# A change to a kernel

A Trainium2 kernel in raw Bass. Each change is traced through the code before it is run; then its result is given, and at the end why.

## The inputs

From the reference program:

~~~python
D_MODEL = 2048
BATCH = 1
SEQ = 256
DEPTH = 1
DEC_BATCH = 8
DEC_SEQ = 4
PAST_LEN = 2048
PAGE_SIZE = 128
N_HEADS = 16
N_KV_HEADS = 4
HEAD_DIM = 64
Q_GROUP = N_HEADS // N_KV_HEADS
ATTN_WIDTH = N_HEADS * HEAD_DIM
KV_WIDTH = N_KV_HEADS * HEAD_DIM
WINDOW = 128
ATTN_BLOCK = 128
ROPE_THETA = 10000.0
POOL_WINDOWS = (2, 4, 8, 16)
N_POOL_GROUPS = 4
POOL_WIDTH = D_MODEL // 2
POOL_GROUP = POOL_WIDTH // N_POOL_GROUPS
POOL_OUT_GROUP = D_MODEL // N_POOL_GROUPS
POOL_HIST = max(POOL_WINDOWS) - 1
IN_WIDTH = ATTN_WIDTH + 2 * KV_WIDTH + POOL_WIDTH + 2 * D_MODEL
PEER_HEADS = 8
N_KEYS = 128
N_EXPERTS = N_KEYS * N_KEYS
D_KEY = 256
HALF_KEY = D_KEY // 2
PEER_TOPK = 16
PEER_CHUNK = 128
ALPHA = (2.0 * DEPTH) ** 0.25
BETA = (8.0 * DEPTH) ** -0.25
LN_EPS = 1e-5
NEG_INF = -1e30
kernel_name = 'hybrid_pool_swa_peer_decode_step'
_drawn_inputs = setup_inputs
def setup_inputs(seed: int = 0) -> dict:
    key = jax.random.key(seed)
    ks = jax.random.split(key, 24)
    f32 = jnp.float32
    buf = min(WINDOW, PAST_LEN)
    nrm = lambda k, shape, scale: jax.random.normal(k, shape, f32) * scale
    return {
        'x_prompt': nrm(ks[0], (BATCH, SEQ, D_MODEL), 1.0),
        'x_sample': nrm(ks[1], (DEC_BATCH, DEC_SEQ, D_MODEL), 1.0),
        'cache_k': nrm(ks[2], (DEC_BATCH, buf, N_KV_HEADS, HEAD_DIM), 1.0),
        'cache_v': nrm(ks[3], (DEC_BATCH, buf, N_KV_HEADS, HEAD_DIM), 1.0),
        'state_pool': nrm(ks[4], (DEC_BATCH, POOL_HIST, POOL_WIDTH), 1.0),
        'w_in': nrm(ks[5], (D_MODEL, IN_WIDTH), D_MODEL ** -0.5),
        'b_in': nrm(ks[6], (IN_WIDTH,), 0.02),
        'attn_sinks': nrm(ks[7], (N_HEADS,), 0.5),
        'w_attn_br': nrm(ks[8], (ATTN_WIDTH, D_MODEL), ATTN_WIDTH ** -0.5),
        'w_pool': nrm(ks[9], (N_POOL_GROUPS, POOL_GROUP, POOL_OUT_GROUP), POOL_GROUP ** -0.5),
        'pool_scale': 1.0 + nrm(ks[10], (N_POOL_GROUPS, POOL_OUT_GROUP), 0.1),
        'w_out': nrm(ks[11], (D_MODEL, D_MODEL), BETA * D_MODEL ** -0.5),
        'ln1_g': 1.0 + nrm(ks[12], (D_MODEL,), 0.02),
        'ln1_b': nrm(ks[13], (D_MODEL,), 0.02),
        'w_query': nrm(ks[14], (D_MODEL, PEER_HEADS * D_KEY), D_MODEL ** -0.5),
        'sub_keys': nrm(ks[15], (PEER_HEADS, 2, N_KEYS, HALF_KEY), HALF_KEY ** -0.5),
        'peer_u': nrm(ks[16], (N_EXPERTS, D_MODEL), D_MODEL ** -0.5),
        'peer_v': nrm(ks[17], (N_EXPERTS, D_MODEL), BETA),
        'ln2_g': 1.0 + nrm(ks[18], (D_MODEL,), 0.02),
        'ln2_b': nrm(ks[19], (D_MODEL,), 0.02),
    }
def setup_inputs(seed=0):
    import zlib
    import numpy as np
    out = dict(_drawn_inputs(seed))
    spreads = {}
    factors = {'b_in': 2.763, 'attn_sinks': 8.0, 'ln2_g': 2.841, 'ln2_b': 2.912}
    for name, (base, spread) in spreads.items():
        noise = np.random.default_rng([zlib.crc32(name.encode()), seed]).standard_normal(out[name].shape)
        drawn = base * np.exp(spread * noise) if base else spread * noise
        out[name] = __import__('jax').numpy.asarray(drawn.astype(out[name].dtype))
    for name, factor in factors.items():
        out[name] = (out[name] * factor).astype(out[name].dtype)
    return out
~~~

## The kernel

This version passes the check below. Parts that the changes do not touch are left out, as marked.

~~~python
from contextlib import ExitStack
import numpy as np
import concourse.bass as bass
from concourse import mybir
F32 = mybir.dt.float32
F32R = mybir.dt.float32r
U32 = mybir.dt.uint32
ALU = mybir.AluOpType
ACT = mybir.ActivationFunctionType
AX_X = mybir.AxisListType.X
P = 128
D = 2048
# ... lines 13 to 15 left out
T = SEQ + NS
# ... lines 17 to 21 left out
PW = D // 2
# ... lines 23 to 27 left out
NEG = -1e30
SCALE = HD ** -0.5
KT = D // P
# ... lines 31 to 37 left out
_u = _o = 0
for _name, (_n, _k) in PHASES.items():
    UNIT0[_name], OUT0[_name] = _u, _o
    _u += _n
    _o += _n * _k
UNITS = _u
BLOCKS = 16
ACT_EV0 = {"u": 0, "kv": 8, "q": 12, "gates": 20, "query": 52, "peer_u": 68}
DVE_EV0 = {"pool": 0, "attn": 16, "out": 32, "peer_v": 48}
# ... lines 47 to 54 stand in the diff
TG = TOKS * 8
H_FIRST = 2
def h_pair(l):
    e = 2 * (l - H_FIRST)
    return range(e, e + 2) if 0 <= e < D // P else ()
FIRST_UNITS = 4
PIECES = 8
W8 = KT * P // PIECES
ROT = (0, 1, 3, 4)
# ... lines 64 to 67 left out
for _name, _n in (("ident", 128), ("cos", T), ("sin", T), ("mask", 2 * WIN), ("smask", WIN + 4 * NS),
# ... lines 69 to 74 left out
for _name, _n in (("b_in", 52), ("scale", 16), ("sink", 16), ("ssink", 4), ("g1", 16), ("b1", 16),
                  ("g2", 16), ("b2", 16)):
# ... lines 77 to 79 left out
def const_table():
# ... lines 81 to 83 left out
    put("ident", np.eye(P))
# ... lines 85 to 91 left out
    put("mask", np.where((j <= WIN + i) & (j > i), 0.0, NEG))
# ... lines 93 to 97 left out
    put("smask", np.concatenate([np.where(j > i, 0.0, NEG),
                                 np.where((new // DS == b) & (new % DS <= i), 0.0, NEG)], 1))
# ... lines 100 to 103 left out
class Tally:
    def __init__(self, sem):
        self.sem, self.base, self.k = sem, 0, 0
    def inc(self, instruction):
        instruction.then_inc(self.sem, 1)
# ... lines 109 to 116 left out
def layer(nc, xT, w_in, w_pool, w_attn, w_out, w_query, keysT, peer_u, peer_v, vecs, consts,
          kcT, vc, stT, k_nat, st_nat,
          yT, kT, vT, uT, us, k_shift, v_shift, st_shift):
    ctx = ExitStack()
    with ctx:
        def sb(name, shape, dt=F32):
            return ctx.enter_context(nc.sbuf_tensor(name, shape, dt))
        def sem(name):
            return ctx.enter_context(nc.semaphore(name))
# ... lines 126 to 130 left out
        R = sb("R", [P, KT, T])
# ... lines 132 to 136 left out
        ones = sb("ones", [P, P])
# ... lines 138 to 160 left out
        GG, o_front = carve(0, 32, T)
# ... lines 162 to 172 left out
        SIN = GG[:, 20:24, :].rearrange("p a t -> p (a t)").rearrange("p (a n) -> p a n", a=8)
        UOUT = GG[:, 30, 0:8 * NS]
        HOUT = GG[:, 31, 0:8 * HIST]
# ... lines 176 to 193 left out
        SQ = GG[:, 26:28, :]
        SUMF, SQF, FIRST, VAR, RS0 = (GG[:, n, :] for n in (22, 23, 24, 25, 28))
# ... lines 196 to 212 left out
        MEAN, o = carve(o, T)
# ... lines 214 to 219 left out
        ps = ctx.enter_context(nc.psum_tensor("ps", [P, 8, 512], F32))
        SB4 = ps[:, 2:6, :]
        SE = ps[:, 2:4, 0:2 * (WIN + NS)]
        TB = ps[:, 6, :]
        OB = ps[:, 7, :]
        SUM, SUMSQ = ps[:, 2, 0:T], ps[:, 5, 0:T]
        LNP = (OB[:, 0:T], ps[:, 2, 0:T])
        TMP, RSTD = ps[:, 5, 0:T], TB[:, 0:T]
# ... lines 228 to 233 stand in the diff
        def C(name):
            return cst[:, CONST[name][0]:CONST[name][1]]
        def V(name):
            return vec[:, VEC[name][0]:VEC[name][1]]
        loaded = [sem(f"half_loaded_{n}") for n in range(4)]
        hi_ready, lo_ready = sem("hi_ready"), sem("lo_ready")
        outs_done = sem("outs_done")
        ev_act, ev_dve = sem("evicted_by_act"), sem("evicted_by_dve")
        x_loaded = [sem(f"x_loaded_{n}") for n in range(8)]
        w_loaded = [[sem(f"first_w_loaded_{q}_{u}") for u in range(FIRST_UNITS)] for q in range(PIECES)]
        w0_hi, w0_lo = sem("first_w_hi"), sem("first_w_lo")
        vec_in = sem("vec_in")
        x_hi, x_lo = sem("x_hi_ready"), sem("x_lo_ready")
        consts_in, keys_cached, values_cached, sinks_in, state_in, keys_in, x_again = (
            sem(n) for n in ("consts_in", "keys_cached", "values_cached", "sinks_in", "state_in", "keys_in", "x_again"))
        d_split, k_rope, q_rope = sem("pooled_split"), sem("k_rotated"), sem("q_rotated")
        q_side = sem("sample_q_side_by_side")
        dve = sem("dve_order")
        v_turned, v_copied = sem("v_turned"), sem("v_copied")
        s_scores = sem("s_scores")
        s_sm, s_exp, s_prob = sem("s_shifted"), sem("s_exp"), sem("s_probs")
        s_pt, s_ptc, s_pv, s_oh, s_ol = (sem(n) for n in (
            "s_probs_turned", "s_probs_copied", "s_pv", "s_o_hi", "s_o_lo"))
        h_q, h_scores, h_sm, h_exp, h_prob = (sem(n) for n in (
            "h_q_staged", "h_scores", "h_shifted", "h_exp", "h_probs"))
        h_pt, h_ptc, h_pv, h_oh, h_ol = (sem(n) for n in (
# ... lines 260 to 267 stand in the diff
        gr_hi, gr_lo, gb_hi, gb_lo = (sem(n) for n in ("gr_hi", "gr_lo", "g_b_hi", "g_b_lo"))
        q_normed = sem("query_normed")
        sc_ev = sem("key_scores_copied")
        r_pe, r_exp_in, r_exp, r_idx = (sem(n) for n in (
            "route_pe", "route_shifted", "route_exp", "route_choices"))
        oh_ready, g_ev, g_stored = sem("onehots_ready"), sem("gates_evicted"), sem("gates_stored")
        a_stored = [sem("gelu_stored_0"), sem("gelu_stored_1")]
        blk_in = [sem("block_in_0"), sem("block_in_1")]
        act_ready, y_init = sem("gated_ready"), sem("y_init")
        stored, u_stored, kv_stored = sem("outputs_stored"), sem("u_stored"), sem("kv_stored")
        ones_set = sem("ones_set")
        u_rows, state_set = sem("u_rows_gathered"), sem("pool_state_set")
# ... lines 280 to 282 left out
        def bc(ap, axis, n):
            a = ap.unsqueeze(axis)
            shape = list(a.shape)
            shape[axis] = n
            return a.broadcast_to(shape)
        def block_piece(sp, b, s, n, i=None):
# ... lines 289 to 294 left out
            if n == 0 and i is not None:
                sp.wait_ge(act_ready, 8 * (2 * i + s + 1))
                for m in range(2):
                    sp.wait_ge(a_stored[m], 16 * (2 * i + s + 3) + 1)
            sp.dma_start(dst, src).then_inc(blk_in[s], 16)
        def gate_bank(j, t):
            return ps[:, 2 + 2 * (j % 2) + t // 2, 256 * (t % 2):256 * (t % 2) + 256].rearrange(
# ... lines 302 to 309 left out
        def tile_shifted(engine, n, e):
            if e < 4:
                engine.wait_ge(shifted, 4 * n + e + 1)
            else:
                engine.wait_ge(ev_dve, NORM_EV0[n] + e + 1)
        def norm_first(ve, own, link, n, take, scale):
            marks, done = {}, NORM_EV0[n]
            def centre(e):
                ve.wait_ge(ev_dve, done + e + 1)
                ve.scalar_tensor_tensor(out=R[:, e, :], in0=TB[:, 0:T], scalar=-float(KT // 2), in1=R[:, e, :],
                                        op0=ALU.mult, op1=ALU.add).then_inc(shifted, 1)
            def centre_ahead(e):
                marks[e] = own.inc(ve.scalar_tensor_tensor(
                    out=R[:, e, :], in0=TB[:, 0:T], scalar=-float(KT // 2) / scale, in1=R[:, e, :],
                    op0=ALU.mult, op1=ALU.add))
            def add_sum(e):
                tile_shifted(ve, n, e)
                if e == 0:
                    marks["sum"] = own.inc(ve.tensor_copy(SUM, R[:, e, :]))
                    return
                ve.wait_ge(dve, marks["sum"])
                if e < KT - 2:
                    marks["sum"] = own.inc(ve.tensor_tensor(SUM, SUM, R[:, e, :], ALU.add))
                else:
                    ve.tensor_tensor(SUMF, SUM, R[:, e, :], ALU.add).then_inc(ln_dve, 1)
            def add_square(e):
                ve.wait_ge(squared, KT * n + e + 1)
                if e == 0:
                    ve.tensor_copy(SUMSQ, SQ[:, 0]).then_inc(sq_added, 1)
                    return
                ve.wait_ge(sq_added, (KT - 2) * n + e)
                if e < KT - 2:
                    ve.tensor_tensor(SUMSQ, SUMSQ, SQ[:, e % 2], ALU.add).then_inc(sq_added, 1)
                else:
                    ve.tensor_tensor(SQF, SUMSQ, SQ[:, e % 2], ALU.add).then_inc(ln_dve, 1)
            def low(e):
                if n == 0:
                    ve.wait_ge(gr_hi, e + 1)
                    ve.scalar_tensor_tensor(out=bl[:, e, 0:T], in0=R[:, e, :], scalar=V("g1")[:, e:e + 1],
                                            in1=bh[:, e, 0:T].bitcast(F32), op0=ALU.mult, op1=ALU.subtract)\
# ... lines 350 to 356 left out
            ve.tensor_tensor(FIRST, R[:, 0, :], R[:, 1, :], ALU.add).then_inc(ln_dve, 1)
            for e in range(2, 4):
                take(e)
            ve.wait_ge(ln_pe, 3 * n + 1)
            for e in range(4):
                centre(e)
            for e in range(4, KT):
                if e > 6:
                    finish(e - 1)
                centre_ahead(e)
                ve.wait_ge(dve, marks[e])
                take(e)
                for f in {4: (0, 1), 5: (2, 3), 6: (4, 5)}.get(e, ()):
                    finish(f)
# ... lines 371 to 376 stand in the diff
                act.wait_ge(sq_added, (KT - 2) * n + e - 1)
            act.activation(SQ[:, e % 2], R[:, e, :], ACT.Square).then_inc(squared, 1)
            if n == 0:
                act.activation(bh[:, e, 0:T], R[:, e, :], ACT.Copy, scale=V("g1")[:, e:e + 1]).then_inc(gr_hi, 1)
        def norm_stats(ve, link):
            ve.wait_ge(ln_pe, 2)
            ve.tensor_copy(MEAN, LNP[0]).then_inc(ln_mean, 1)
            ve.wait_ge(ln_mean, 1)
            link(ve.tensor_tensor(VAR, LNP[0], MEAN, ALU.mult))
            ve.wait_ge(ln_pe, 3)
            ve.scalar_tensor_tensor(out=TMP, in0=LNP[1], scalar=EPS, in1=VAR, op0=ALU.add, op1=ALU.subtract)\
                .then_inc(ln_var, 1)
            ve.wait_ge(ln_sqrt, 1)
            link(ve.reciprocal(RSTD, VAR))
            link(ve.tensor_copy(RS0, RSTD))
            link(ve.tensor_tensor(VAR, RSTD, RS0, ALU.mult))
# ... lines 393 to 412 stand in the diff
            ve.wait_ge(ln_sqrt, 2)
            link(ve.reciprocal(RP, dev))
            link(ve.tensor_tensor(w, RP, var, ALU.mult))
# ... lines 416 to 439 stand in the diff
        def norm_c(pe, n):
            pe.wait_ge(ln_dve, 3 * n + 1)
            pe.matmul(TB[:, 0:T], ones[:, :], FIRST, start=True, stop=True).then_inc(ln_pe, 1)
        def norm_sums(pe):
            pe.wait_ge(ln_dve, 2)
            pe.matmul(LNP[0], ones[:, :], SUMF, start=True, stop=False)
            tile_shifted(pe, 0, KT - 1)
            pe.matmul(LNP[0], ones[:, :], R[:, KT - 1, :], start=False, stop=True).then_inc(ln_pe, 1)
            pe.wait_ge(ln_dve, 3)
            pe.matmul(LNP[1], ones[:, :], SQF, start=True, stop=False)
            pe.wait_ge(squared, KT)
            pe.matmul(LNP[1], ones[:, :], SQ[:, (KT - 1) % 2], start=False, stop=True).then_inc(ln_pe, 1)
        def last_sums(pe):
            def columns(k, a, start):
                for c in range(3):
# ... lines 455 to 473 stand in the diff
                out = HO[c][r, P * (g // 2):P * (g // 2) + P]
                for kb, pr in enumerate(probs):
                    last = pe.matmul(out, VN[:, kb, g * HD:g * HD + HD], pr[:, g, :],
                                     start=(kb == 0), stop=(kb == len(probs) - 1))
            return last
        @block.sync
        def _(sp):
            head_sinks = bc(vecs[0, VEC["sink"][0]:VEC["sink"][1]], 1, DS)
            def load(src, u0, i, j):
                for h in range(2):
                    sp.wait_ge(lo_ready, 2 * (u0 + j) + h - 3 + i * 4)
                    sp.dma_start(raw[:, j % 2, h * HU:h * HU + HU], src[:, h * HU:h * HU + HU])\
                        .then_inc(loaded[2 * (j % 2) + h], 16)
            def stream(src, u0, n, first=0):
                with sp.Fori(0, n // 2) as i:
                    for j in range(2):
                        load(src[first + 2 * i + j], u0, i, j)
            for q in range(PIECES):
                x, s = slice(2 * q, 2 * q + 2), slice(W8 * q, W8 * q + W8)
                sp.dma_start(R[:, x, :], xT[:, x, :]).then_inc(x_loaded[q], 16)
                for u in range(FIRST_UNITS):
                    sp.dma_start(first_w(u, raw, RAW2)[:, s], w_in[u, :, s]).then_inc(w_loaded[q][u], 16)
            sp.dma_start(vec[:, :], vecs).then_inc(vec_in, 16)
            for u in (4, 5):
                for h in range(2):
                    sp.wait_ge(w0_lo, FIRST_UNITS * (4 * h + 3) + u - 3)
                    sp.dma_start(raw[:, u % 2, h * HU:h * HU + HU], w_in[u, :, h * HU:h * HU + HU])\
                        .then_inc(loaded[2 * (u % 2) + h], 16)
            sp.dma_start(cst[:, :], consts).then_inc(consts_in, 16)
            sp.dma_start(SIN, stT).then_inc(state_in, 16)
            stream(w_in, 6, 18, first=6)
            sp.wait_ge(d_split, PG)
            sp.wait_ge(u_stored, 32)
            sp.wait_ge(q_rope, 2)
            sp.dma_start(KC[:, :, :, 0:WIN], kcT).then_inc(keys_cached, 16)
            sp.dma_start(VC, vc).then_inc(values_cached, 16)
            for odd in range(2):
                sp.dma_start(SS[64 * odd:64 * odd + 64, 0:1], head_sinks, allow_slow_non_contiguous=True)\
                    .then_inc(sinks_in, 16)
            stream(w_in, 24, 28, first=24)
# ... lines 514 to 516 left out
            sp.wait_ge(h_pv, 2 * QG)
            sp.wait_ge(kv_stored, 32)
            sp.dma_start(R[:, :, :], xT).then_inc(x_again, 16)
            stream(w_out, UNIT0["out"], 8)
            sp.wait_ge(ev_dve, DVE_EV0["attn"] + KT)
            sp.dma_start(SK, keysT).then_inc(keys_in, 16)
            stream(w_out, UNIT0["out"] + 8, 8, first=8)
            stream(w_query, UNIT0["query"], 16)
            stream(peer_u, UNIT0["peer_u"], (BLOCKS - 1) * 8)
            sp.wait_ge(g_stored, 64 * WITH + 65)
            for n in range(2):
                sp.wait_ge(a_stored[n], 33)
            for j in range(8):
                load(peer_u[(BLOCKS - 1) * 8 + j], UNIT0["peer_u"] + (BLOCKS - 1) * 8, 0, j)
                block_piece(sp, j // 4, j // 4, j % 4)
            with sp.Fori(0, BLOCKS // 2 - 1) as i:
                for s in range(2):
                    for j in range(8):
                        load(peer_v[16 * i + 8 * s + j], UNIT0["peer_v"] + 8 * s, 8 * i, j)
# ... lines 536 to 548 stand in the diff
                pool.wait_ge(hi_ready, mark)
                s = slice(h * HU, h * HU + HU)
                pool.tensor_tensor(wl[:, j, s], raw[:, j, s], wh[:, j, s].bitcast(F32),
                                   ALU.subtract).then_inc(lo_ready, 1)
            def lower(i, j):
                for h in range(2):
                    lower_half(j, h, 4 * i + 2 * j + h + 1)
            pool.wait_ge(w0_lo, FIRST_UNITS * PIECES)
            pool.sem_inc(lo_ready, 2 * FIRST_UNITS)
# ... lines 558 to 562 left out
        def _(act):
            def hi(phase, i, j):
# ... lines 565 to 567 left out
                for h in range(2):
                    act.wait_ge(loaded[2 * k + h], 16 * ((UNIT0[phase] - FIRST_UNITS) // 2 + (j + 1) // 2 + 1) + i * 8)
                    s = slice(h * HU, h * HU + HU)
                    act.activation(wh[:, k, s], raw[:, k, s], ACT.Copy).then_inc(hi_ready, 1)
            def wait_out(phase, n):
                act.wait_ge(outs_done, OUT0[phase] + n + 2)
            def units(phase, n, first, body, step=2):
                with act.Fori(0, n // step) as i:
                    for j in range(step):
                        hi(phase, first + step * i, j)
                        body(first + step * i, j)
# ... lines 579 to 581 left out
            for q in range(PIECES):
                x, s = slice(2 * q, 2 * q + 2), slice(W8 * q, W8 * q + W8)
                act.wait_ge(x_loaded[q], 16)
                act.activation(ah[:, x, :], R[:, x, :], ACT.Copy).then_inc(x_hi, 1)
                for u in range(FIRST_UNITS):
                    act.wait_ge(w_loaded[q][u], 16)
                    act.activation(first_w(u, wh, WH2)[:, s], first_w(u, raw, RAW2)[:, s], ACT.Copy)\
# ... lines 589 to 592 left out
            def ev_u(i, j, bank=None):
                bank = j if bank is None else bank
                wait_out("u", i + j)
                bias = V("b_in")[:, bass.ds(i + j, 1)]
                act.activation(UP[:, bass.ds(i + j, 1), 16:16 + SEQ], ps[:, bank:bank + 1, 0:SEQ], ACT.Identity,
                               bias=bias)
                act.activation(US[:, bass.ds(i + j, 1), :, 16:20].rearrange("p a b s -> p (a b) s"),
                               ps[:, bank, SEQ:T].rearrange("p (b s) -> p b s", b=DB),
                               ACT.Identity, bias=bias).then_inc(ev_act, 1)
            act.wait_ge(outs_done, 2)
            for h in range(2):
                act.wait_ge(loaded[h], 16)
                s = slice(h * HU, h * HU + HU)
                act.activation(wh[:, 0, s], raw[:, 0, s], ACT.Copy).then_inc(hi_ready, 1)
# ... lines 607 to 609 left out
            act.activation(bh[:, :, T:T + 1], V("g1").unsqueeze(2), ACT.Copy).then_inc(gb_hi, 1)
            act.activation(bh[:, :, T + 1:T + 2], V("b1").unsqueeze(2), ACT.Copy).then_inc(gb_hi, 1)
            act.wait_ge(ev_act, 8)
            act.activation(HOUT.rearrange("p (a s) -> p a s", a=8), UP[:, :, 16 + SEQ - HIST:], ACT.Copy)\
                .then_inc(u_rows, 1)
            act.activation(UOUT.rearrange("p (a s) -> p a s", a=8 * DB),
                           US[:, :, :, 16:20].rearrange("p a b s -> p (a b) s"), ACT.Copy).then_inc(u_rows, 1)
            act.wait_ge(x_lo, 8)
            def ev_kv(i, j):
                wait_out("kv", i + j)
                act.activation(R[:, bass.ds(8 + i + j, 1), :], ps[:, j:j + 1, 0:T], ACT.Identity,
                               bias=V("b_in")[:, bass.ds(8 + i + j, 1)]).then_inc(ev_act, 1)
            def ev_q(i, j):
                wait_out("q", i + j)
                act.activation(R[:, bass.ds(i + j, 1), :], ps[:, j:j + 1, 0:T], ACT.Identity,
                               bias=V("b_in")[:, bass.ds(12 + i + j, 1)]).then_inc(ev_act, 1)
            def ev_gate(i, j):
                wait_out("gates", i + j)
                act.activation(GG[:, bass.ds(i + j, 1), :], ps[:, j % 2:j % 2 + 1, 0:T], ACT.Sigmoid,
                               bias=V("b_in")[:, bass.ds(20 + i + j, 1)]).then_inc(ev_act, 1)
# ... lines 630 to 638 left out
            for j in range(SAMPLE_UNITS):
                if j == 0:
                    act.wait_ge(v_turned, 1)
                    act.wait_ge(d_split, PG)
                    act.activation(VN, TB.rearrange("p (a b) -> p a b", a=2), ACT.Copy).then_inc(v_copied, 1)
                    act.activation(VS[0:NS, :], OB[0:NS, 0:KW], ACT.Copy).then_inc(v_copied, 1)
# ... lines 645 to 648 left out
                if j == 5:
                    act.wait_ge(s_pt, 1)
                    act.activation(CS, TB.rearrange("p (a b) -> p a b", a=4), ACT.Copy).then_inc(s_ptc, 1)
                    act.activation(SM[0:NS].rearrange("p a b -> p (a b)")[:, 0:4 * P],
                                   ps[0:NS, 2, :], ACT.Copy).then_inc(s_ptc, 1)
                hi("gates", 0, j)
                if j == 7:
                    act.wait_ge(s_pv, 1)
                    for odd in range(2):
                        act.activation(own_rows(bh, odd), own_cols(odd), ACT.Copy).then_inc(s_oh, 1)
                ev_gate(0, j)
            def attn_out(m, c):
                act.wait_ge(h_pv, 2 * m + c + 1)
                act.activation(o_tiles(bh, m, c), HO[c].rearrange("p (a b) -> p a b", a=2), ACT.Copy)\
                    .then_inc(h_oh, 1)
            with act.Fori(0, QG) as m:
                first = SAMPLE_UNITS + HEAD_UNITS * m
                for j in range(HEAD_UNITS):
# ... lines 667 to 673 left out
                    if j in (3, 4, 5):
# ... lines 675 to 677 left out
                        act.activation(dst, TB.rearrange("p (a b) -> p a b", a=4), ACT.Copy).then_inc(h_ptc, 1)
                    hi("gates", first, j)
                    if j == 5:
                        attn_out(m, 0)
                    ev_gate(first, j)
                attn_out(m, 1)
            act.dma_start(k_shift, k_nat[:, DS:, :]).then_inc(stored, 16)
            act.dma_start(v_shift, vc[DS:, :, :]).then_inc(stored, 16)
            act.dma_start(st_shift, st_nat[:, DS:, :]).then_inc(stored, 16)
# ... lines 687 to 696 left out
            def ev_query(l):
# ... lines 698 to 700 left out
                for e in h_pair(l):
                    g, b = V("g1")[:, e:e + 1], V("b1")[:, e:e + 1]
                    act.wait_ge(n_aff, e + 1)
                    act.activation(ah[:, e, :], R[:, e, :], ACT.Identity, scale=g, bias=b).then_inc(n_hi, 1)
                    act.wait_ge(n_hi, e + 1)
                    act.activation(R[:, e, :], R[:, e, :], ACT.Identity, scale=g, bias=b).then_inc(n_full, 1)
# ... lines 707 to 710 left out
            def ev_peer(i, j):
# ... lines 712 to 714 left out
                act.activation(ST[:, j // 4, j % 4, :], ps[:, j % 2, 0:T], ACT.Gelu).then_inc(ev_act, 1)
# ... lines 716 to 746 left out
            with act.Fori(0, 60) as i:
                for j in range(2):
                    hi("peer_v", 2 * i, j)
            for u in range(8):
                if u < 7:
                    hi("peer_v", 120 + u - u % 2, u % 2)
                for e in {2: range(5)}.get(u, (2 * u - 1, 2 * u) if u > 2 else ()):
                    norm_tile(act, 1, e)
# ... lines 755 to 768 stand in the diff
            def link(instruction):
                ve.wait_ge(dve, own.inc(instruction))
            for s in (h_prob, h_ol, g_ev):
                ve.sem_inc(s, 1)
            ve.memset(tiny[:, :], 0.0)
            ve.memset(ones[:, :], 1.0 / D).then_inc(ones_set, 1)
            ve.wait_ge(ones_set, 1)
            for q in range(PIECES):
                x, s = slice(2 * q, 2 * q + 2), slice(W8 * q, W8 * q + W8)
                ve.wait_ge(x_hi, q + 1)
                ve.tensor_tensor(al[:, x, :], R[:, x, :], ah[:, x, :].bitcast(F32), ALU.subtract).then_inc(x_lo, 1)
                for u in range(FIRST_UNITS):
                    ve.wait_ge(w0_hi, FIRST_UNITS * q + u + 1)
                    ve.tensor_tensor(first_w(u, wl, WL2)[:, s], first_w(u, raw, RAW2)[:, s],
                                     first_w(u, wh, WH2)[:, s].bitcast(F32), ALU.subtract).then_inc(w0_lo, 1)
# ... lines 784 to 788 left out
            for n, name in enumerate(("g1", "b1")):
                ve.wait_ge(gb_hi, n + 1)
                ve.tensor_tensor(bl[:, :, T + n:T + n + 1], V(name).unsqueeze(2),
                                 bh[:, :, T + n:T + n + 1].bitcast(F32), ALU.subtract).then_inc(gb_lo, 1)
# ... lines 793 to 795 left out
            for g in range(PG):
                t = slice(2 * g, 2 * g + 2)
                src = (UP[:, t], US[:, t])
                for level in range(g + 1):
# ... lines 800 to 802 left out
                    ve.tensor_tensor(dst[0][:, :, lo:], src[0][:, :, lo:], src[0][:, :, lo - step:-step], ALU.add)
                    link(ve.tensor_tensor(dst[1][:, :, :, lo:], src[1][:, :, :, lo:],
                                          src[1][:, :, :, lo - step:-step], ALU.add))
                    src = dst
                link(ve.tensor_tensor(src[0][:, :, 16:32], src[0][:, :, 16:32], bc(ratio[:, g, :], 1, 2), ALU.mult))
                w = 1.0 / (2 << g)
                ve.scalar_tensor_tensor(out=PD[:, :, 0:SEQ], in0=src[0][:, :, 16:], scalar=w,
                                        in1=UP[:, t, 16:], op0=ALU.mult, op1=ALU.subtract)
                for k in range(2):
                    last = ve.scalar_tensor_tensor(
                        out=PD[:, k, SEQ:T].rearrange("p (b s) -> p b s", b=DB), in0=src[1][:, k, :, 16:],
                        scalar=w, in1=US[:, 2 * g + k, :, 16:], op0=ALU.mult, op1=ALU.subtract)
                link(last)
                link(ve.tensor_copy(bh[:, t, 0:T], PD))
                ve.tensor_tensor(bl[:, t, 0:T], PD, bh[:, t, 0:T].bitcast(F32), ALU.subtract).then_inc(d_split, 1)
                ve.wait_ge(d_split, g + 1)
            angles = ps[:, 4, 0:T], ps[:, 5, 0:T]
            for bank, name in zip(angles, ("cos", "sin")):
                link(ve.tensor_copy(bank, C(name)))
            def rope(a, b, t0, t1, n, done):
                cos, sin = (bc(t, 1, n) for t in angles)
                ve.tensor_tensor(t0, b, sin, ALU.mult)
                link(ve.tensor_tensor(t1, a, sin, ALU.mult))
                ve.tensor_tensor(a, a, cos, ALU.mult)
                link(ve.tensor_tensor(b, b, cos, ALU.mult))
                ve.tensor_tensor(a, a, t0, ALU.subtract)
                last = ve.tensor_tensor(b, b, t1, ALU.add)
# ... lines 830 to 838 left out
            def softmax(buf, n, sink, x, shifted):
                link(ve.tensor_reduce(SX[:, 0, x], buf[:, :, 0:n], AX_X, ALU.max))
                link(ve.tensor_tensor(SX[:, 0, x], SX[:, 0, x], sink, ALU.max))
                ve.tensor_tensor(SX[:, 1, x], sink, SX[:, 0, x], ALU.subtract).then_inc(shifted, 1)
                ve.tensor_tensor(buf[:, :, 0:n], buf[:, :, 0:n], bc(SX[:, 0, x], 2, n), ALU.subtract)\
                    .then_inc(shifted, 1)
            def divide(buf, n, x, exped, value, done):
                ve.wait_ge(exped, value)
                link(ve.tensor_reduce(SX[:, 2, x], buf[:, :, 0:n], AX_X, ALU.add))
                link(ve.tensor_tensor(SX[:, 2, x], SX[:, 2, x], SX[:, 1, x], ALU.add))
                link(ve.reciprocal(SX[:, 3, x], SX[:, 2, x]))
                ve.tensor_tensor(buf[:, :, 0:n], buf[:, :, 0:n], bc(SX[:, 3, x], 2, n), ALU.mult)\
# ... lines 851 to 859 left out
            for half in range(2):
                last = ve.tensor_copy(KC[:, half, :, WIN:], bc(K2[:, half, SEQ:T], 1, DB))
# ... lines 862 to 875 left out
            for a in range(2):
                ve.scalar_tensor_tensor(out=SM[:, 2 * a:2 * a + 2, 0:WIN], in0=cached[:, a, :, 0:WIN], scalar=SCALE,
                                        in1=bc(mask[:, 0:WIN], 1, 2), op0=ALU.mult, op1=ALU.add)
# ... lines 879 to 897 left out
            with ve.Fori(0, QG) as m:
# ... lines 899 to 911 left out
                for c in range(2):
                    ve.wait_ge(h_oh, 2 * m + c + 1)
                    ve.tensor_tensor(o_tiles(bl, m, c), HO[c].rearrange("p (a b) -> p a b", a=2),
                                     o_tiles(bh, m, c).bitcast(F32), ALU.subtract).then_inc(h_ol, 1)
                own.stop(QG)
            for o in range(16):
                ve.wait_ge(outs_done, OUT0["pool"] + o + 2)
                ve.scalar_tensor_tensor(out=GG[:, o, :], in0=ps[:, ROT[o % 4], 0:T], scalar=V("scale")[:, o:o + 1],
                                        in1=GG[:, o, :], op0=ALU.mult, op1=ALU.mult).then_inc(ev_dve, 1)
            ve.wait_ge(ev_dve, 16)
            with ve.Fori(0, 4) as i:
                own.start(i, 4 * 3)
                for j in range(4):
# ... lines 925 to 930 left out
                    ve.tensor_tensor(al[:, bass.ds(o, 1), :], m, ah[:, bass.ds(o, 1), :].bitcast(F32),
                                     ALU.subtract).then_inc(ev_dve, 1)
                own.stop(4)
            ve.wait_ge(x_again, 16)
            def take_out(e):
                ve.wait_ge(outs_done, OUT0["out"] + e + 2)
                ve.scalar_tensor_tensor(out=R[:, e, :], in0=R[:, e, :], scalar=ALPHA, in1=ps[:, e % 2, 0:T],
                                        op0=ALU.mult, op1=ALU.add).then_inc(ev_dve, 1)
# ... lines 939 to 946 left out
            def ev_query(l):
# ... lines 948 to 954 left out
                ve.tensor_tensor(QT[:, l % 2, :], QT[:, l % 2, :], RSTD, ALU.mult).then_inc(q_normed, 1)
            def h_tile(e):
                link(ve.tensor_tensor(R[:, e, :], R[:, e, :], LNP[0], ALU.subtract))
                ve.tensor_tensor(R[:, e, :], R[:, e, :], RSTD, ALU.mult).then_inc(n_aff, 1)
            def h_low(e):
                ve.wait_ge(n_full, e + 2)
                ve.tensor_tensor(al[:, e:e + 2, :], R[:, e:e + 2, :], ah[:, e:e + 2, :].bitcast(F32),
                                 ALU.subtract).then_inc(n_lo, 1)
# ... lines 963 to 973 left out
            ve.tensor_scalar(R[:, :, :], R[:, :, :], ALPHA, None, ALU.mult).then_inc(y_init, 1)
# ... lines 975 to 995 left out
            for h in range(0, PH, 2):
                for n in range(2):
                    a, b = (TV[:, :, 2 * (h + n) + half, :] for half in range(2))
                    for c in range(CH):
                        mark = own.inc(ve.tensor_tensor(LS[:, n, c, :].rearrange("p (a b) -> p a b", a=16),
                                                        bc(a[:, c], 2, 16), bc(b[:, c], 1, 16), ALU.add))
# ... lines 1002 to 1006 left out
            ve.tensor_tensor(flat(CV), flat(CV), flat(CS1).broadcast_to([TC, CH * PH, TOPK]), ALU.subtract)\
# ... lines 1008 to 1016 left out
            for c in range(CH):
                for half, (x, out) in enumerate(((X1, I1), (X2, I2))):
                    e4 = picked.rearrange("p (h k) j -> p h k j", h=PH)
                    ks = bc(bc(iota16, 1, PH), 2, TOPK)
                    link(ve.tensor_tensor(e4, bc(x[:, c], 3, 16), ks, ALU.is_equal))
                    names = TI[:, c].rearrange("p (h s) j -> p s h j", s=2)[:, half]
                    link(ve.tensor_tensor(e4, e4, bc(names, 2, TOPK), ALU.mult))
                    link(ve.tensor_reduce(out[:, c].rearrange("p h k -> p (h k)"), picked, AX_X, ALU.add))
            ve.wait_ge(r_exp, 1)
            link(ve.tensor_reduce(flat(CS1).rearrange("p a b -> p (a b)"), flat(CV), AX_X, ALU.add))
            link(ve.reciprocal(CS1, CS1))
            ve.tensor_tensor(flat(GA), flat(CV), flat(CS1).broadcast_to([TC, CH * PH, TOPK]), ALU.mult)\
                .then_inc(r_idx, 1)
            for n, dst in enumerate((I1T, I2T, gT[:, :])):
                ve.wait_ge(r_pe, NHALF + n + 1)
                link(ve.tensor_copy(dst, ps[:, 4 + n, 0:T]))
            link(ve.tensor_copy(gh[:, :], gT[:, :]))
            link(ve.tensor_tensor(gl[:, :], gT[:, :], gh[:, :].bitcast(F32), ALU.subtract))
            e1, marks = ps[:, 6, :].rearrange("p (t e) -> p t e", t=TOKS), {}
            iotas = ps[:, 7, :].rearrange("p (t e) -> p t e", t=TOKS)
            link(ve.tensor_copy(iotas, bc(C("iota"), 1, TOKS)))
# ... lines 1038 to 1043 left out
            def one_hots(i, j):
                ve.tensor_tensor(OH[:, j % 2, 0], iotas, spread(I2T, i, j), ALU.is_equal)
                ve.wait_ge(dve, marks["e1"])
                for half, g in enumerate((gh, gl)):
                    last = ve.tensor_tensor(OH[:, j % 2, 1 + half], e1, spread(g, i, j).bitcast(F32), ALU.mult)
                last.then_inc(oh_ready, 1)
            def gate_step(i, j, ahead):
                n = 8 * i + j
                ve.wait_ge(r_pe, NHALF + 3 + n + 1)
                both = ps[:, 2 + 2 * (j % 2):4 + 2 * (j % 2), :].rearrange("p b (t s e) -> p (b t) s e", t=2, s=2)
# ... lines 1054 to 1061 left out
                ve.tensor_tensor(to[:, :, :, TOKS * j:TOKS * j + TOKS].rearrange("p a e t -> p t (a e)"),
                                 both[:, :, 0, :], GS, ALU.add).then_inc(g_ev, 1)
# ... lines 1064 to 1075 left out
            def gate(s, e):
                a = AB[:, s, e, :].rearrange("p (w t) -> p w t", w=WITH)
                g = GB[:, s].rearrange("p w (e t) -> p w e t", e=8)[:, :, e, :]
                link(ve.tensor_tensor(a, a, g, ALU.mult))
                link(ve.tensor_copy(bh[:, 8 * s + e, 0:T], AB[:, s, e, :]))
                ve.tensor_tensor(bl[:, 8 * s + e, 0:T], AB[:, s, e, :], bh[:, 8 * s + e, 0:T].bitcast(F32),
                                 ALU.subtract).then_inc(act_ready, 1)
            def take(o, j, i):
                ve.wait_ge(outs_done, OUT0["peer_v"] + i + o + 2)
                ve.tensor_tensor(R[:, j, :], R[:, j, :], ps[:, ROT[(o + 2) % 4], 0:T], ALU.add).then_inc(ev_dve, 1)
# ... lines 1086 to 1098 left out
                        take(16 * s + 2 * u + j, 2 * u + j, 32 * i)
            with ve.Fori(0, BLOCKS // 2 - 1) as i:
                own.start(i, 32)
                for s in range(2):
                    v_block(i, s)
                own.stop(BLOCKS // 2 - 1)
            v_block(BLOCKS // 2 - 1, 0)
            def take_last(e):
                ve.wait_ge(outs_done, OUT0["peer_v"] + 16 * (BLOCKS - 1) + e + 2)
# ... lines 1108 to 1113 stand in the diff
        def _(pe):
            def product(bank, slot, tiles, mh, ml, u, m_wait=None, cols=T):
                out = ps[:, bank, 0:cols]
                for first in range(0, len(tiles), 8):
                    half = list(enumerate(tiles))[first:first + 8]
                    for n, (t, k) in half:
                        w = wh[:, slot, t * P:t * P + P]
                        if t % 8 == 0:
                            pe.wait_ge(hi_ready, 2 * u + t // 8 + 1)
# ... lines 1123 to 1126 left out
                    for n, (t, k) in half:
                        if t % 8 == 0:
                            pe.wait_ge(lo_ready, 2 * u + t // 8 + 1)
                        last = pe.matmul(out, wl[:, slot, t * P:t * P + P], mh(k), start=False,
                                         stop=(n == len(tiles) - 1))
# ... lines 1132 to 1138 left out
            def units(phase, n, first, evicted, ev0, t, step=2):
                with pe.Fori(0, n // step) as i:
                    for j in range(step):
                        unit(phase, evicted, ev0, first + step * i, j, a_op(t[0]), a_op(t[1]))
# ... lines 1143 to 1146 left out
            for _ in range(7):
                pe.matmul(OB[:, 0:P], ones[:, :], ones[:, :], start=True, stop=True)
            def first_products(q, u, m, ready):
                pe.wait_ge(ready, q + 1)
                pe.wait_ge(w0_hi, FIRST_UNITS * q + u + 1)
                for k in (2 * q, 2 * q + 1):
                    pe.matmul(ps[:, u, 0:T], first_w(u, wh, WH2)[:, k * P:k * P + P], m[:, k, :],
                              start=(k == 0 and m is ah), stop=False)
            def first_low(q, u):
                pe.wait_ge(w0_lo, FIRST_UNITS * q + u + 1)
                for k in (2 * q, 2 * q + 1):
                    last = pe.matmul(ps[:, u, 0:T], first_w(u, wl, WL2)[:, k * P:k * P + P], ah[:, k, :],
# ... lines 1159 to 1177 left out
            def gate_unit(first, j):
                unit("gates", ev_act, ACT_EV0["gates"], first, j, a_op(ah), a_op(al))
            pe.wait_ge(ev_act, 12)
            pe.wait_ge(consts_in, 16)
            for c in range(2):
                for v in range(2):
                    pe.transpose(TB[:, (2 * c + v) * P:(2 * c + v + 1) * P], V2[:, v, c * P:c * P + P], ident)
            for v in range(2):
                last = pe.transpose(OB[0:NS, v * P:v * P + P], V2[:, v, SEQ:T], ident)
            last.then_inc(v_turned, 1)
            for j in range(SAMPLE_UNITS):
                if j == 3:
                    pe.wait_ge(q_side, 1)
                    pe.wait_ge(keys_cached, 16)
                    for p in range(DB // 2):
                        for half in range(2):
                            for odd in range(2):
                                b, n = 2 * p + odd, WIN + NS
                                last = pe.matmul(ps[64 * odd:64 * odd + 64, 2 + p // 2, n * (p % 2):n * (p % 2) + n],
# ... lines 1197 to 1199 left out
                if j == 5:
                    pe.wait_ge(s_prob, 1)
                    for g in range(KVH):
                        pe.transpose(TB[:, g * P:g * P + P], SM[:, g, 0:WIN], ident)
                    for g in range(KVH):
                        last = pe.transpose(ps[0:NS, 2, g * P:g * P + P], SM[:, g, WIN:WIN + NS], ident)
# ... lines 1206 to 1229 left out
            with pe.Fori(0, QG) as m:
                first = SAMPLE_UNITS + HEAD_UNITS * m
# ... lines 1232 to 1390 left out
def kernel(x_prompt, x_sample, cache_k, cache_v, state_pool, w_in, b_in, attn_sinks, w_attn_br,
# ... lines 1392 to 1413 left out
        np.repeat(attn_sinks.reshape(KVH, QG).T, NS, axis=0),
        ln1_g.reshape(KT, P).T, ln1_b.reshape(KT, P).T, ln2_g.reshape(KT, P).T, ln2_b.reshape(KT, P).T], axis=1)
# ... lines 1416 to 1440 left out
    yT, kT, vT, uT, us, k_shift, v_shift, st_shift = (got[f"out_{k}"] for k in outs)
# ... lines 1442 to 1452 left out
~~~

## The check

Each version is built for the chip and then run in the instruction-level simulator with its race detector on. The run must end, and the outputs must be finite and agree with the reference within bounds. A version can fail by a data race, a semaphore race, a deadlock, NaN or inf, wrong values, a read of memory that it has not written, or a refusal by the build. The simulator fills memory that was never written with NaN and refuses most reads of bytes that still belong to an earlier tile. The race detector takes semaphore waits and drains, with what follows from them, as order. Queue order serves between TensorE's matmuls and transposes, except in the row-tile case below; on another engine it does not order a compute instruction's write after an earlier compute instruction's read, whatever the distance. It also counts as data races, when nothing orders them, two engines on one PSUM bank and 32-partition quadrant, reads included; two matmuls from different row tiles of one tiling mode into one bank and quadrant; and two Pool instructions in which different Q7 cores both read or both write the same 16 partitions, the cores being counted from each operand's start partition. A wait on an engine's compute instruction covers its earlier compute instructions. Most reads of SBUF or PSUM bytes last written under another tensor's name are refused, padding included.

## Change 1, to the kernel above

~~~diff
--- before.py
+++ after.py
@@ -47,8 +47,10 @@
 NORM_EV0 = DVE_EV0["out"], DVE_EV0["peer_v"] + 16 * (BLOCKS - 1)
 SAMPLE_UNITS = 8
 HEAD_UNITS = (32 - SAMPLE_UNITS) // QG
-POOL_PAIRS = range(2, 8)
-AFFINE = 13
+CENTRE_POOL = (range(4, 6), range(7, 9), range(10, 12), range(14, 15))
+CENTRE_PE = (3, 6, 9, 12, 13, 15)
+CENTRE_DVE = (0, 1, 2)
+BY_ACT, BY_POOL, BY_DVE = (*range(6), 7, 9, 11, 13), (6, 8, 10, 12, 14), (15,)
 TOK3 = T // 3
 BEFORE, WITH = 5, 9
 TOKS = T // (WITH * 8)
@@ -228,6 +230,8 @@
         STAT = ps[0:TOK3, 3, 0:3], ps[0:TOK3, 4, 0:3]
         S3 = GG[0:TOK3, 29, 128:146].rearrange("p (n c) -> p n c", c=3)
         RP, RP1 = ps[0:TOK3, 4, 3:6], ps[0:TOK3, 4, 6:9]
+        SUMA, NEG = GG[:, 21, :], GG[:, 31, 0:P]
+        CEN = [ps[:, b, 0:T] for b in (0, 1, 2, 5, 3, 4)]
         ONE, DIAG = GG[0:TOK3, 29, 0:P], GG[0:TOK3, 30, :].rearrange("p (c t) -> p c t", c=3)
         HO = (OB[:, 0:256], OB[:, 256:512])
         ident = cst[:, CONST["ident"][0]:CONST["ident"][1]]
@@ -260,8 +264,9 @@
             "h_probs_turned", "h_probs_copied", "h_pv", "h_o_hi", "h_o_lo"))
         ln_pe, ln_dve, n_aff, n_hi, n_lo = (sem(n) for n in (
             "ln_pe", "ln_dve", "ln_scaled", "h_hi", "h_lo"))
-        n_full, y_affine = sem("h_ready"), sem("y_affine_by_dve")
-        ln_mean, ln_pcentred = sem("ln_mean"), sem("ln_centred_by_pool")
+        n_full, y_affine, y_pool = sem("h_ready"), sem("y_affine_by_dve"), sem("y_affine_by_pool")
+        ln_mean, ln_pcentred, ln_tcentred = sem("ln_mean"), sem("ln_centred_by_pool"), sem("ln_centred_by_pe")
+        sum_full, rstd_copied = sem("last_sum_full"), sem("rstd_copied")
         ln_centred, ln_var, ln_sqrt, y_normed = (sem(n) for n in (
             "ln_centred", "ln_variance", "ln_sqrt", "y_normed"))
         shifted, squared, sq_added = sem("r_shifted"), sem("r_squared"), sem("square_added")
@@ -371,6 +376,10 @@
                 for f in {4: (0, 1), 5: (2, 3), 6: (4, 5)}.get(e, (e - 1,)):
                     low(f)
             low(KT - 1)
+            if n == 1:
+                ve.wait_ge(ln_dve, 3 + 3)
+                tile_shifted(ve, 1, KT - 1)
+                ve.tensor_tensor(SUMA, SUMF, R[:, KT - 1, :], ALU.add).then_inc(sum_full, 1)
         def norm_tile(act, n, e):
             tile_shifted(act, n, e)
             if e >= 2:
@@ -393,20 +402,14 @@
             link(ve.scalar_tensor_tensor(out=VAR, in0=TMP, scalar=-0.5, in1=VAR, op0=ALU.mult, op1=ALU.mult))
             link(ve.scalar_tensor_tensor(out=RSTD, in0=VAR, scalar=1.5, in1=RSTD, op0=ALU.add, op1=ALU.mult))
         def norm_last(ve, link):
-            by_pool = [2 * p + j for p in POOL_PAIRS for j in range(2)]
-            own_tiles = [e for e in range(KT) if e not in by_pool]
             def affine(e):
                 ve.wait_ge(n_aff, KT + e + 1)
                 ve.tensor_scalar(R[:, e, :], R[:, e, :], V("g2")[:, e:e + 1], V("b2")[:, e:e + 1],
                                  ALU.mult, ALU.add).then_inc(y_affine, 1)
-            def centre(e):
-                ve.tensor_tensor(R[:, e, :], R[:, e, :], LNP[0], ALU.subtract).then_inc(ln_centred, 1)
             mean, var, dev, w = (S3[:, n] for n in range(4))
             ve.wait_ge(ln_pe, 3 + 2)
             link(ve.tensor_copy(mean, STAT[0]))
             link(ve.tensor_tensor(w, STAT[0], mean, ALU.mult))
-            ve.wait_ge(ln_mean, 2)
-            centre(own_tiles[0])
             ve.wait_ge(ln_pe, 3 + 3)
             ve.scalar_tensor_tensor(out=var, in0=STAT[1], scalar=EPS, in1=w, op0=ALU.add, op1=ALU.subtract)\
                 .then_inc(ln_var, 1)
@@ -416,24 +419,32 @@
             link(ve.scalar_tensor_tensor(out=w, in0=RP, scalar=-0.5, in1=w, op0=ALU.mult, op1=ALU.mult))
             link(ve.scalar_tensor_tensor(out=RP1, in0=w, scalar=1.5, in1=RP, op0=ALU.add, op1=ALU.mult))
             ve.tensor_tensor(DIAG, bc(ident[0:TOK3, 0:TOK3], 1, 3), bc(RP1, 2, TOK3), ALU.mult).then_inc(ln_dve, 1)
-            for e in own_tiles[1:]:
-                centre(e)
             ve.wait_ge(ln_pe, 3 + 4)
+            for e in CENTRE_DVE:
+                ve.tensor_tensor(R[:, e, :], R[:, e, :], LNP[0], ALU.subtract).then_inc(ln_centred, 1)
+            ve.wait_ge(ln_pe, 3 + 5)
             for e in range(KT):
-                if e in by_pool:
-                    ve.wait_ge(ln_pcentred, by_pool.index(e) // 2 + 1)
+                if e in CENTRE_PE:
+                    ve.wait_ge(ln_tcentred, CENTRE_PE.index(e) + 1)
+                    ve.wait_ge(rstd_copied, 1)
+                    ve.tensor_tensor(R[:, e, :], CEN[CENTRE_PE.index(e)], RS0, ALU.mult).then_inc(n_aff, 1)
+                    continue
+                if e in CENTRE_DVE:
+                    ve.wait_ge(ln_centred, CENTRE_DVE.index(e) + 1)
                 else:
-                    ve.wait_ge(ln_centred, own_tiles.index(e) + 1)
+                    ve.wait_ge(ln_pcentred, sum(1 for tiles in CENTRE_POOL if tiles[0] <= e))
                 ve.tensor_tensor(R[:, e, :], R[:, e, :], RSTD, ALU.mult).then_inc(n_aff, 1)
-                if e - 2 >= AFFINE:
-                    affine(e - 2)
-            for e in range(KT - 2, KT):
+            for e in BY_DVE:
                 affine(e)
         def norm_pool(pool):
             pool.wait_ge(ln_mean, 2)
-            for p in POOL_PAIRS:
-                r = R[:, 2 * p:2 * p + 2, :]
-                pool.tensor_tensor(r, r, bc(MEAN, 1, 2), ALU.subtract).then_inc(ln_pcentred, 1)
+            for tiles in CENTRE_POOL:
+                r = R[:, tiles[0]:tiles[-1] + 1, :]
+                pool.tensor_tensor(r, r, bc(MEAN, 1, len(tiles)), ALU.subtract).then_inc(ln_pcentred, 1)
+            for e in BY_POOL:
+                pool.wait_ge(n_aff, KT + e + 1)
+                pool.tensor_scalar(R[:, e, :], R[:, e, :], V("g2")[:, e:e + 1], V("b2")[:, e:e + 1],
+                                   ALU.mult, ALU.add).then_inc(y_pool, 1)
         def norm_act(act):
             act.wait_ge(ln_var, 1)
             act.activation(VAR, TMP, ACT.Sqrt).then_inc(ln_sqrt, 1)
@@ -455,19 +466,23 @@
                     last = pe.matmul(STAT[k][:, c:c + 1], a[:, c * TOK3:c * TOK3 + TOK3],
                                      ones[:, 0:1], start=(start and c == 0), stop=(not start and c == 2))
                 return last
-            sums = SUMF, SQF
-            last = R[:, KT - 1, :], SQ[:, (KT - 1) % 2]
+            def centre(n):
+                pe.matmul(CEN[n], ident, R[:, CENTRE_PE[n], :], start=True, stop=False)
+                pe.matmul(CEN[n], NEG, SUMA, start=False, stop=True).then_inc(ln_tcentred, 1)
             pe.wait_ge(ln_dve, 3 + 3)
-            pe.matmul(LNP[0], ones[:, :], SUMF, start=True, stop=False)
-            for k in range(2):
-                columns(k, sums[k], True)
+            columns(0, SUMF, True)
+            columns(1, SQF, True)
             tile_shifted(pe, 1, KT - 1)
-            pe.matmul(LNP[0], ones[:, :], last[0], start=False, stop=True)
-            columns(0, last[0], False).then_inc(ln_pe, 1)
+            columns(0, R[:, KT - 1, :], False).then_inc(ln_pe, 1)
             pe.wait_ge(squared, 2 * KT)
-            columns(1, last[1], False).then_inc(ln_pe, 1)
+            columns(1, SQ[:, (KT - 1) % 2], False).then_inc(ln_pe, 1)
+            pe.wait_ge(sum_full, 1)
+            pe.matmul(LNP[0], ones[:, :], SUMA, start=True, stop=True).then_inc(ln_pe, 1)
+            centre(0)
             pe.wait_ge(ln_dve, 3 + 4)
             pe.matmul(RSTD, ONE, DIAG.rearrange("p c t -> p (c t)"), start=True, stop=True).then_inc(ln_pe, 1)
+            for n in range(1, len(CENTRE_PE)):
+                centre(n)
         def values(pe, c, probs):
             for g in range(KVH):
                 r = slice(64 * (g % 2), 64 * (g % 2) + 64)
@@ -536,13 +551,21 @@
                         if j < 4:
                             block_piece(sp, 2 * i + s + 2, s, j, i)
             stream(peer_v, UNIT0["peer_v"] + 112, 16, first=112)
-            for e in range(0, KT, 2):
-                if e < AFFINE:
-                    sp.wait_ge(y_normed, min(e + 2, AFFINE))
-                if e + 2 > AFFINE:
-                    sp.wait_ge(y_affine, e + 2 - AFFINE)
-                sp.dma_start(yT[:, e:e + 2, :], R[:, e:e + 2, :]).then_inc(stored, 16)
-            sp.wait_ge(stored, 16 * (3 + KT // 2))
+            def store(first, end):
+                for e in range(first, end):
+                    if e in BY_ACT:
+                        sp.wait_ge(y_normed, BY_ACT.index(e) + 1)
+                    elif e in BY_POOL:
+                        sp.wait_ge(y_pool, BY_POOL.index(e) + 1)
+                    else:
+                        sp.wait_ge(y_affine, BY_DVE.index(e) + 1)
+                sp.dma_start(yT[:, first:end, :], R[:, first:end, :]).then_inc(stored, 16)
+            for e in range(2):
+                store(e, e + 1)
+            for e in range(2, KT - 2, 2):
+                store(e, e + 2)
+            store(KT - 1, KT)
+            sp.wait_ge(stored, 16 * (3 + 2 + 6 + 2))
         @block.gpsimd
         def _(pool):
             def lower_half(j, h, mark):
@@ -755,14 +778,18 @@
                 if u == 6:
                     act.activation(tiny[:, 1:2], tiny[:, 0:1], ACT.Sqrt)
             norm_tile(act, 1, KT - 1)
-            act.wait_ge(ln_pe, 3 + 2)
-            act.activation(MEAN, LNP[0], ACT.Copy).then_inc(ln_mean, 1)
             act.wait_ge(ln_var, 2)
             act.activation(S3[:, 2], S3[:, 1], ACT.Sqrt).then_inc(ln_sqrt, 1)
-            for e in range(AFFINE):
+            act.wait_ge(ln_pe, 3 + 4)
+            act.activation(MEAN, LNP[0], ACT.Copy).then_inc(ln_mean, 1)
+            act.wait_ge(ln_pe, 3 + 5)
+            act.activation(RS0, RSTD, ACT.Copy).then_inc(rstd_copied, 1)
+            for e in BY_ACT:
                 act.wait_ge(n_aff, KT + e + 1)
                 act.activation(R[:, e, :], R[:, e, :], ACT.Identity, scale=V("g2")[:, e:e + 1],
                                bias=V("b2")[:, e:e + 1]).then_inc(y_normed, 1)
+            act.wait_ge(y_pool, len(BY_POOL))
+            act.dma_start(yT[:, KT - 2, :], R[:, KT - 2, :]).then_inc(stored, 16)
         @block.vector
         def _(ve):
             own = Tally(dve)
@@ -1108,6 +1135,7 @@
                 ve.tensor_tensor(R[:, e, :], R[:, e, :], ps[:, ROT[(e + 2) % 4], 0:T], ALU.add).then_inc(ev_dve, 1)
             ve.wait_ge(act_ready, 8 * BLOCKS)
             link(ve.memset(ONE, 1.0))
+            link(ve.memset(NEG, -1.0 / D))
             norm_first(ve, own, link, 1, take_last, 1.0)
             norm_last(ve, link)
         @block.tensor
~~~

### Trace

1. Hunks in order.
- Constants: `CENTRE_POOL`, `CENTRE_PE`, `CENTRE_DVE` split the 16 tiles' centring. `BY_ACT`, `BY_POOL`, `BY_DVE` split the affine.
- Views: `SUMA` = GG tile 21, `NEG` = GG tile 31 columns 0:128, `CEN` = banks 0, 1, 2, 5, 3, 4.
- Semaphores: `y_pool`, `ln_tcentred`, `sum_full`, `rstd_copied`.
- `norm_first`: for n == 1, DVE forms `SUMA`.
- `norm_last`: the DVE wait on `ln_mean` is gone. Centring of tiles 0 to 2 follows ln_pe 7, and scaling follows ln_pe 8.
- `norm_pool`: new tile runs and five affines.
- `last_sums`: LNP[0] is now one matmul on `SUMA`, with six centring pairs added.
- SP stores are re-cut, and ACT issues one store.
- ACT tail: the MEAN copy waits for ln_pe 7, and a new RS0 copy waits for ln_pe 8.
- DVE: memset of `NEG`.

2. Sizes and partition of tiles. T = 256 + 32 = 288 and TOK3 = 96. Pool centres 4, 5; 7, 8; 10, 11; 14. PE centres 3, 6, 9, 12, 13, 15. DVE centres 0, 1, 2. That is 7 + 6 + 3 = 16, each once. The affine lists have 10 + 5 + 1 = 16 tiles, each once. For e = 4 the `ln_pcentred` count is 1, for e = 8 it is 2, for e = 14 it is 4. These match Pool's increments.

3. Do the ln_pe numbers hold? Norm 0 makes 1 (`norm_c`), 2 and 3. In norm 1, `norm_c` makes 4, the two `columns` increments 5 and 6, LNP[0] 7 and RSTD 8. DVE's `3 + 2`, `3 + 3`, `3 + 4`, `3 + 5` name those events. ln_dve in norm 1 is FIRST 4, SUMF and SQF 5 and 6, DIAG 7. PE's `ln_dve, 3 + 3` and `3 + 4` fit.

4. Could the order hang? PE computes 5, 6 and 7 without DIAG. DVE needs 5, then 6, then `ln_sqrt` 2 from ACT. ACT reaches its Sqrt after `ln_var` 2 and before waiting for 7. DIAG then lets PE make 8. `sum_full` comes from `norm_first`, which DVE finishes before `norm_last`. No cycle appears in the printed lines.

5. Is the arithmetic right? `ident` times R, plus `NEG` (-1/D) transposed times `SUMA`, gives R minus the mean. `SUMA` is SUMF plus tile 15, and SUMF covers tiles 0 to 14. LNP[0] with `ones` = 1/D gives the same mean. Both operands of each matmul are SBUF views and the output is 288 fp32 columns, 1152 bytes, within one bank. DVE's product takes one PSUM input, CEN, with RS0 in SBUF, so it is legal.

6. Reuse of the CEN banks by PE. Bank 0 was last read by `take_last(14)` and bank 1 by `take_last(15)`. Both precede `sum_full`. Bank 2 (SUM) and bank 5 (SUMSQ) were last read by the instructions that raised ln_dve to 6. Bank 3 (STAT[0]) was read ahead of DIAG. Bank 4 holds STAT[1], RP and RP1, and DIAG is its last reader. PE waits `ln_dve, 3 + 4` before centre(1) to centre(5). These banks close.

7. R hazards. DVE overwrites R[3] only after `ln_tcentred` 1, when PE's read has completed. ACT's Square reads are covered because PE waited `squared, 2 * KT` before ln_pe 6, which DVE waited on. Pool starts after `ln_mean` 2, which follows ln_pe 7 and so all of them. No fault lies there.

8. LNP[0] is OB, bank 7, all four quadrants. Who reads it after PE's matmul raises ln_pe to 7?
- ACT: `act.wait_ge(ln_pe, 3 + 4)`, then `act.activation(MEAN, LNP[0], ACT.Copy).then_inc(ln_mean, 1)`.
- DVE: `ve.wait_ge(ln_pe, 3 + 4)`, then for tiles 0, 1, 2 `ve.tensor_tensor(R[:, e, :], R[:, e, :], LNP[0], ALU.subtract)`.
The old code had `ve.wait_ge(ln_mean, 2)` before its first such subtraction, which put ACT's read first. That wait was removed. Does another edge replace it? DVE's last wait on ACT before the subtractions is `ln_sqrt` 2, raised by the Sqrt ahead of the MEAN copy, so it does not cover the copy. DVE next waits on ln_pe 8, which PE makes from DIAG with no wait on `ln_mean`. In the other direction, ACT's wait on ln_pe 7 does not depend on DVE's subtractions. The two reads are unordered. The Trainium skill's PSUM page says two engines reading the same bank and quadrant at once collide, ScalarE with VectorE reads included, with wrong data for the readers.

9. Does the same happen with RSTD, bank 6? ACT waits for ln_pe 8 and copies RSTD to RS0. DVE waits for ln_pe 8 and at e = 0 multiplies R[0] by RSTD from bank 6, after `ln_centred` 1 only. `rstd_copied` is first waited at e = 3, so e = 0, 1, 2 are unordered with ACT's copy. This is a second conflict of the same kind.

10. Remaining places. Stores: ACT's three shifts, SP's 2 + 6 + 1 and ACT's one make 13, equal to 3 + 2 + 6 + 2. ACT's store of tile 14 waits for `y_pool` 5, whose last increment is tile 14. `NEG` is written with `link`, before FIRST, so PE's later waits cover it. It also shadows the module constant inside `layer`; no printed line of `layer` uses the constant, and left-out lines cannot be judged. Whether GG tile 21 is free this late rests on left-out carving.

11. Forecast: counts, values and bank reuse hold on the printed lines. The bank 7 reads by ACT and DVE, both released by ln_pe 7 with nothing between them, are unordered on every schedule and come first. Bank 6 follows the same way. The race detector should report a PSUM bank conflict.

Verdict before the run: it fails with a data race (chance of passing: 4 in 100).

### Result

The version failed with a data race.

~~~text
PsumBankConflict: PSUM bank conflict (core 0): DVE READ(ps) and the earlier Activation READ(ps) both use PSUM bank 7, partitions 0-31, and nothing orders them: the earlier instruction is Activation instruction #1144 and engine DVE is only synchronized with Activation instructions through #1143.
Prior Instruction I-2608 : ACT Activation wait:S[ln_pe]>=7 out=[dt.float32@F_set+13272:[[15879, 128], [1, 288]]] in=[dt.float32@ps_set+3584:[[4096, 128], [1, 288]], 0, 1, 0] func=ActivationFunctionType.Copy  update:S[ln_mean]++1
Current Instruction I-5287 : DVE TensorTensor wait:S[ln_pe]>=7 out=[dt.float32@R_set:[[4608, 128], [1, 288]]] in=[dt.float32@R_set:[[4608, 128], [1, 288]], dt.float32@ps_set+3584:[[4096, 128], [1, 288]]] op=AluOpType.subtract  update:S[ln_centred]++1
  F
~~~

## Trying a fix

Step 8 found this fault: Activation #1144 (I-2608, `MEAN` copy) and DVE I-5287 (tile 0) read bank 7 after `ln_pe` 7, while DVE knows Activation only through #1143. DVE needs `ln_mean` 2 there, and `rstd_copied` before tile 0 for step 9's bank 6.

~~~diff
--- before.py
+++ after.py
@@ -421,11 +421,12 @@
             ve.tensor_tensor(DIAG, bc(ident[0:TOK3, 0:TOK3], 1, 3), bc(RP1, 2, TOK3), ALU.mult).then_inc(ln_dve, 1)
             ve.wait_ge(ln_pe, 3 + 4)
+            ve.wait_ge(ln_mean, 2)
             for e in CENTRE_DVE:
                 ve.tensor_tensor(R[:, e, :], R[:, e, :], LNP[0], ALU.subtract).then_inc(ln_centred, 1)
             ve.wait_ge(ln_pe, 3 + 5)
+            ve.wait_ge(rstd_copied, 1)
             for e in range(KT):
                 if e in CENTRE_PE:
                     ve.wait_ge(ln_tcentred, CENTRE_PE.index(e) + 1)
-                    ve.wait_ge(rstd_copied, 1)
                     ve.tensor_tensor(R[:, e, :], CEN[CENTRE_PE.index(e)], RS0, ALU.mult).then_inc(n_aff, 1)
                     continue
~~~

Both ACT copies now finish before DVE reads the same bank. No cycle arises: ACT's copies need only `ln_pe` 7 and 8, and PE makes 8 from DIAG, which DVE issues before either new wait. No count changes. The remaining risk is a fault hidden behind the first, such as left-out uses of GG tile 21 or of the shadowed `NEG`; the printed lines show none. Chance of passing: 88 in 100.

The patched version passed the check.

The run confirms the two waits together; the patched version was not run on a chip. It cures the fault: ACT finishes each copy before the DVE reads that were unordered with it. The bank 6 hunk, `ve.wait_ge(rstd_copied, 1)` ahead of the loop, was not tested alone, so its need rests on the printed waits. Given up is the chance for DVE's first subtraction and first scaling to overlap ACT's copies; all else in the change stays.

## Why change 1 failed

The deciding rule comes from the check and the Trainium skill's PSUM page: two engines on one bank and quadrant need order, reads included. Before the change `ve.wait_ge(ln_mean, 2)` stood ahead of the first subtraction and gave that order. The page measured ScalarE-read with VectorE-read collisions giving an error and wrong data, so a chip would be exposed as well. This kernel's overlap on a chip is not run.

The trace in hindsight. The forecast before the first run was right, and step 8 decided it: it named both readers, the bank, the dropped wait and why `ln_sqrt` 2 does not cover the copy.

Step 9's second conflict, ACT's RS0 copy against DVE's products for tiles 0, 1 and 2, follows from the printed waits but was never reported: the failing run stopped at bank 7, and the patched version mended both places at once.

Step 10 left `SUMA`'s place in GG tile 21 and the reuse of the name `NEG` open, on left-out lines. The patched version changes neither and passed, so neither made this check fail.

To carry over. When a change drops a wait on another engine's completed PSUM read, or adds a second engine's read of a matmul's output, check whether both engines are now released together onto one bank and quadrant, even if both only read.
